# A change to a kernel

A Trainium2 kernel in Tile. Each change is traced through the code before it is run; then its result is given, and at the end why.

## The inputs

From the reference program:

~~~python
D_MODEL = 1024
BATCH = 1
SEQ = 128
DEPTH = 2
DEC_BATCH = 1
DEC_SEQ = 512
PAST_LEN = 128
GRID_W = 64
ROPE_THETA = 10000.0
Q_BLOCK = 128
EPS = 1e-6
N_EVEN = (DEPTH + 1) // 2
N_ODD = DEPTH // 2
MLA_HEADS = 8
MLA_Q_LORA = 384
MLA_KV_LORA = 256
MLA_NOPE = 64
MLA_ROPE = 32
MLA_V = 64
MLA_W = MLA_HEADS * MLA_V
GQA_HEADS = 8
GQA_KV_HEADS = 2
GQA_HD = 64
GQA_W = GQA_HEADS * GQA_HD
MLSTM_HEADS = 4
MLSTM_HD = 128
MLSTM_CHUNK = 64
MLSTM_W = MLSTM_HEADS * MLSTM_HD
F_BIAS_OFFSET = 3.0
DIFF_HEADS = 4
DIFF_QK = 64
DIFF_V = 128
DIFF_W = DIFF_HEADS * DIFF_V
MIX_W = MLA_W + GQA_W
EVEN_SPLITS = (MLA_Q_LORA, MLA_KV_LORA, MLA_ROPE, MLA_W,
               GQA_HEADS * GQA_HD, GQA_KV_HEADS * GQA_HD, GQA_KV_HEADS * GQA_HD, GQA_W)
ODD_SPLITS = (MLSTM_W, MLSTM_W, MLSTM_W, MLSTM_W, 4 * MLSTM_HEADS, MLSTM_W,
              DIFF_HEADS * 2 * DIFF_QK, DIFF_HEADS * 2 * DIFF_QK, DIFF_HEADS * DIFF_V, DIFF_W)
EVEN_IN = sum(EVEN_SPLITS)
ODD_IN = sum(ODD_SPLITS)
~~~

The reference program's inputs, by name, type and shape:

~~~text
x_prompt: float32 [1, 128, 1024]
x_sample: float32 [1, 512, 1024]
cache_mla_ckv: float32 [1, 1, 128, 256]
cache_mla_krope: float32 [1, 1, 128, 32]
cache_gqa_k: float32 [1, 1, 128, 2, 64]
cache_gqa_v: float32 [1, 1, 128, 2, 64]
state_mlstm_C: float32 [1, 1, 2, 4, 128, 128]
state_mlstm_n: float32 [1, 1, 2, 4, 128]
state_mlstm_m: float32 [1, 1, 2, 4]
cache_diff_k: float32 [1, 1, 128, 4, 128]
cache_diff_v: float32 [1, 1, 128, 4, 128]
c: float32 [1, 1024]
c_ctx: float32 [1024]
e_norm_g: float32 [1, 1024]
e_ada_w: float32 [1, 1024, 3072]
e_ada_b: float32 [1, 3072]
e_w_in: float32 [1, 1024, 2464]
e_mla_qnorm_g: float32 [1, 384]
e_mla_w_uq: float32 [1, 384, 768]
e_mla_kvnorm_g: float32 [1, 256]
e_mla_w_ukv: float32 [1, 256, 1024]
e_gqa_qnorm_g: float32 [1, 64]
e_gqa_knorm_g: float32 [1, 64]
e_w_out: float32 [1, 1024, 1024]
o_norm_g: float32 [1, 1024]
o_ada_w: float32 [1, 1024, 3072]
o_ada_b: float32 [1, 3072]
o_w_in: float32 [1, 1024, 4624]
o_mlstm_gate_b: float32 [1, 16]
o_mlstm_norm_g: float32 [1, 512]
o_diff_lambda: float32 [1, 4, 64]
o_diff_norm_g: float32 [1, 128]
o_w_out: float32 [1, 1024, 1024]
final_norm_g: float32 [1024]
~~~

## The kernel

This version passes the check below. Parts that the changes do not touch are left out, as marked.

~~~python
import math
from contextlib import ExitStack, contextmanager
import numpy as np
import concourse.bacc as bacc
import concourse.bass as bass
import concourse.tile as tile
from concourse import mybir
F32 = mybir.dt.float32
F32R = mybir.dt.float32r
AF = mybir.ActivationFunctionType
ALU = mybir.AluOpType
AX = mybir.AxisListType
# ... lines 13 to 27 left out
class K:
# ... lines 29 to 53 left out
        raw = self.wp.tile([128, 1024], F32, tag="raw", name="raw", bufs=3)
# ... lines 55 to 80 left out
    def drain(self, toks, evac, lag=3):
        rest = []
        for t in toks:
            rest.append(evac(t))
            if len(rest) > lag and rest[-1 - lag]:
                rest[-1 - lag]()
        for f in rest[-lag:]:
# ... lines 88 to 138 left out
        at = next(k for k in reversed(range(len(now))) if now[k] is first) + 1
# ... lines 140 to 146 left out
            raw = to[i] if to else self.wp.tile([128, 1024], F32, tag="raw", name="raw", bufs=3)
# ... lines 148 to 150 left out
    def ada_cols(self, L, kk, pool, tag, bufs, raws=None, split=False):
        nc = self.nc
        raws = raws or self.ada_load(L, kk)
        ps = pool.tile([128, 1024 if tag == "tp" else 512], F32, tag=tag, name="ada", bufs=bufs)
        for kr in range(8):
            g = kr % 4
            nc.tensor.matmul(ps[32 * g:32 * g + 32, 0:256], lhsT=self.sc[:, kr, :], rhs=raws[kr // 4][:, kr % 4],
                             start=kr < 4, stop=kr >= 4, tile_position=(0, 32 * g))
        part = self.st.tile([128, 256], F32, tag="adap", name="adap", bufs=1)
        nc.scalar.copy(part, ps[:, 0:256])
        def rest():
            for i in range(2):
                nc.tensor.transpose(ps[:, 256 + 128 * i:384 + 128 * i], part[:, i * 128:i * 128 + 128], self.ident)
            red = self.st.tile([128, 2, 2], F32, tag="adar", name="adar", bufs=2)
            nc.vector.tensor_reduce(out=red, in_=ps[:, 256:512].rearrange("p (i g j) -> p i j g", i=2, g=4)[:, :, 0:2],
                                    axis=AX.X, op=ALU.add)
            vg, vs, vc = (V_EG, V_EBS, V_EBC) if L == "e" else (V_OG, V_OBS, V_OBC)
            G, S = self.GS[L]
            nc.vector.tensor_scalar(out=S[:, kk, :], in0=red[:, 0], scalar1=self.cols[:, vs + kk:vs + kk + 1],
                                    scalar2=None, op0=ALU.add)
            t = self.st.tile([128, 2], F32, tag="adat", name="adat", bufs=2)
            nc.vector.tensor_scalar(out=t, in0=red[:, 1], scalar1=self.cols[:, vc + kk:vc + kk + 1],
                                    scalar2=1.0, op0=ALU.add, op1=ALU.add)
            nc.vector.tensor_scalar(out=G[:, kk, :], in0=t, scalar1=self.cols[:, vg + kk:vg + kk + 1],
                                    scalar2=None, op0=ALU.mult)
        if split:
            return rest
        rest()
    def ada_gate_part(self, L, kk, pool, tag, bufs):
        nc = self.nc
        raw = self.wp.tile([128, 1024], F32, tag="raw", name="raw", bufs=3)
        rv = raw.rearrange("p (a b) -> p a b", a=8)
        nc.sync.dma_start(rv, self.A[L + "ada_g"][kk])
        ps = pool.tile([128, 512], F32, tag=tag, name="gps", bufs=bufs)
# ... lines 185 to 191 left out
        bias = self.st.tile([128, 256], F32, tag="gbias", name="gbias", bufs=1)
        nc.sync.dma_start(bias, self.A[L + "ada_bg"])
        ps = pool.tile([128, 512], F32, tag=tag, name="gsum", bufs=bufs)
# ... lines 195 to 205 left out
    def run(self):
        tc, nc, A = self.tc, self.nc, self.A
        with ExitStack() as es:
            main = es.enter_context(tc.tile_pool(name="main", bufs=1))
# ... lines 210 to 214 left out
            self.C = tc.alloc_tile_pool(name="C", bufs=1, side="right", reuse_waits="tile")
# ... lines 216 to 245 left out
    def even(self):
        tc, nc, A, O = self.tc, self.nc, self.A, self.O
        ident = self.ident
        pool = lambda name, side, **k: tc.alloc_tile_pool(name=name, bufs=1, side=side, reuse_waits="tile", **k)
# ... lines 250 to 253 left out
        L = pool("L", "right")
        ps = pool("psE", None, space=PSUM)
# ... lines 256 to 268 left out
        ps = pool("psA", None, space=PSUM)
        self.prep_ps = lambda: ps.tile([128, 512], F32, tag="pr", name="qtp", bufs=1)
# ... lines 271 to 279 left out
    def even_linear(self, E, EM, H, L, ps):
# ... lines 281 to 288 left out
        xT = self.st.tile([128, 8, 640], F32, tag="ogx", name="xT", bufs=1)
# ... lines 290 to 304 left out
        R = self.st.tile([128, 640], F32, tag="sq", name="R", bufs=1)
# ... lines 306 to 329 left out
        def cols(kk):
            if 0 < kk < 7:
                ada.append(self.ada_load("e", kk + 1, raws[kk + 1]))
            fin[kk] = self.ada_cols("e", kk, ps, ("ada1", "tp")[kk % 2], 1, ada[kk], True)
# ... lines 334 to 383 left out
        cq = self.st.tile([128, 2, 3, 640], F32R, tag="ogx", name="cqT", bufs=1)
        cqT = [cq[:, 0], cq[:, 1]]
        def evA(t, acc):
            u = L.tile([128, 512], F32, tag="u", name="u1", bufs=4)[:, 0:416]
            nc.scalar.copy(u, acc)
            def rest():
                r = self.rsqrt(self.sumsq(u[:, 0:384], 1, 384), 1, 384)
                nc.vector.scalar_tensor_tensor(out=u[:, 0:384], in0=u[:, 0:384], scalar=r,
                                               in1=self.rows[:, R_QN:R_QN + 384], op0=ALU.mult, op1=ALU.mult)
                if t == 0:
                    nc.scalar.dma_start(O["krope"], u[:, 384:416])
                else:
                    v = u[:, 384:416].rearrange("p (h w) -> p h w", h=1)
                    self.rope(v, v, *ropeA(t), 1, 32, L)
                tp = ps.tile([128, 1024], F32, tag="tp", name="tp", bufs=1) if t % 2 else \
                    ps.tile([128, 512], F32, tag="ada1", name="tp", bufs=1)
                for k in range(3):
                    nc.tensor.transpose(tp[:, k * 128:k * 128 + 128], u[:, k * 128:k * 128 + 128], ident)
                nc.tensor.transpose(tp[0:32, 384:512], u[:, 384:416], ident)
                s = slice(t * 128, t * 128 + 128)
                v = tp[:, 0:384].rearrange("p (k t) -> p k t", k=3)
                self.split_psum(cqT[0][:, :, s], cqT[1][:, :, s], v)
                k0 = kcol(t)
                self.split_psum(krT[0][:, k0:k0 + 128], krT[1][:, k0:k0 + 128], tp[0:32, 384:512])
            return rest
# ... lines 409 to 423 left out
        def evB(t, acc):
# ... lines 425 to 428 left out
            def rest():
                r = self.rsqrt(self.sumsq(u[:, 0:256], 1, 256), 1, 256)
                nc.vector.scalar_tensor_tensor(out=u[:, 0:256], in0=u[:, 0:256], scalar=r,
                                               in1=self.rows[:, R_KVN:R_KVN + 256], op0=ALU.mult, op1=ALU.mult)
                r2 = self.rsqrt(self.sumsq(u[:, 256:384], 2, 64), 2, 64)
                kt = L.tile([128, 2, 64], F32, tag="kt", name="kt", bufs=1)
                nc.vector.tensor_tensor(out=kt, in0=u[:, 256:384].rearrange("p (h w) -> p h w", h=2),
                                        in1=r2[:, :, None].to_broadcast([128, 2, 64]), op=ALU.mult)
                nc.vector.tensor_tensor(out=kt, in0=kt,
                                        in1=self.rows[:, None, R_GK:R_GK + 64].to_broadcast([128, 2, 64]), op=ALU.mult)
                kk = u[:, 256:512].rearrange("p (h j w) -> p h j w", h=2, j=2)
                if t == 0:
                    nc.scalar.dma_start(O["ckv"], u[:, 0:256])
                    nc.scalar.dma_start(O["gk"], kt.rearrange("p h w -> p (h w)"))
                    nc.scalar.dma_start(O["gv"], vb)
                    nc.vector.tensor_copy(kk, kt[:, :, None, :].to_broadcast([128, 2, 2, 64]))
                else:
                    self.rope(kk, kt, *ropeB(t), 2, 64, L, dup=True)
                tp = ps.tile([128, 1024], F32, tag="tp", name="tp", bufs=1) if t % 2 else \
                    ps.tile([128, 512], F32, tag="ada1", name="tp", bufs=1)
                for k in range(4):
                    nc.tensor.transpose(tp[:, k * 128:k * 128 + 128], u[:, k * 128:k * 128 + 128], ident)
                k0 = kcol(t)
                s = slice(k0, k0 + 128)
                two = lambda c: tp[:, c:c + 256].rearrange("p (k t) -> p k t", k=2)
                self.split_psum(ckT[0][:, :, s], ckT[1][:, :, s], two(0))
                self.split_psum(Kb_[:, 0:4:2, s], Kb_[:, 1:4:2, s], two(256))
            return rest
# ... lines 457 to 499 left out
        self.og = self.st.tile([128, 8, 640], F32, tag="ogx", name="og", bufs=1)
# ... lines 501 to 513 left out
    def scores(self, ps, passes, qcols, kcols, out=None):
# ... lines 515 to 540 left out
        return p
    def head_T(self, T, ps, p, k):
        tp = ps.tile([128, 512], F32, tag="t1", name="t1", bufs=2)
        for i in range(4):
            self.nc.tensor.transpose(tp[:, i * 128:i * 128 + 128], p[i][:, k * 128:k * 128 + 128], self.ident)
        pT = T.tile([128, 512], F32, tag="pT", name="pT", bufs=7)
        if k == 2:
            self.nc.vector.tensor_copy(pT, tp)
        else:
            self.nc.scalar.copy(pT, tp)
        return pT
    def head_PV(self, o, V, col, pT, k):
        for j in range(2):
            self.nc.tensor.matmul(o[64 * j:64 * j + 64, 0:256], lhsT=V[:, k, col:col + 64],
                                  rhs=pT[:, 256 * j:256 * j + 256], start=k == 0, stop=k == 4,
                                  tile_position=(0, 64 * j))
    def prompt_quad(self, T, ps, prep, V, cols, m):
        nc = self.nc
        passes = prep()
        yield
        s = ps.tile([128, 2, 512], F32, tag="s2", name="sp", bufs=2)[:, 0]
        for j in range(4):
            c = slice(128 * j, 128 * j + 128)
            for i, (q, k) in enumerate(passes(j)):
                nc.tensor.matmul(s[:, c], lhsT=q, rhs=k, start=i == 0, stop=i == len(passes(j)) - 1)
        nm = T.tile([128, 4], F32, tag="nm4", name="nm4", bufs=1)
        nc.vector.tensor_reduce(out=nm, in_=s.rearrange("p (a b) -> p a b", a=4), axis=AX.X, op=ALU.max, negate=True)
        p = T.tile([128, 4, 128], F32, tag="pp", name="pp", bufs=1)
        sm = T.tile([128, 4], F32, tag="sm4", name="sm4", bufs=1)
        for j in range(4):
            nc.scalar.activation(out=p[:, j], in_=s[:, 128 * j:128 * j + 128], func=AF.Exp, bias=nm[:, j:j + 1],
                                 accum_out=sm[:, j:j + 1])
        nc.vector.reciprocal(sm, sm)
        nc.gpsimd.tensor_tensor(out=p, in0=p, in1=sm[:, :, None].to_broadcast([128, 4, 128]), op=ALU.mult)
        yield
        tp = ps.tile([128, 512], F32, tag="t1", name="t1p", bufs=2)
        for j in range(4):
            nc.tensor.transpose(tp[:, j * 128:j * 128 + 128], p[:, j], self.ident)
        pT = T.tile([128, 512], F32, tag="pT", name="pTp", bufs=7)
        nc.vector.tensor_copy(pT, tp)
        yield
        o = ps.tile([128, 512], F32, tag="t1", name="op", bufs=2)
        for i in range(2):
            for j in range(2):
                h = 2 * i + j
                nc.tensor.matmul(o[64 * j:64 * j + 64, 128 * i:128 * i + 128], lhsT=V[:, 5, cols[h]:cols[h] + 64],
                                 rhs=pT[:, 128 * h:128 * h + 128], start=True, stop=True, tile_position=(0, 64 * j))
        g = self.og[:, m:m + 2, 0:128]
        nc.vector.tensor_tensor(out=g, in0=o[:, 0:256].rearrange("p (a b) -> p a b", a=2), in1=g, op=ALU.mult)
        yield
    def attention(self, T, ps, P, prep, V, cols, side, quads):
        nc = self.nc
        nh = len(cols)
        tiles = {}
        state = {"s": 0}
        def more_scores(upto):
            while state["s"] < min(upto, 4 * nh):
                h, i = divmod(state["s"], 4)
                tiles[h, i] = self.head_scores(T, ps, P[h], i)
                state["s"] += 1
        stages = (x for q in quads for x in q)
        more_scores(4)
        next(stages, None)
        next(stages, None)
        def values(h, pt):
            o = ps.tile([128, 512], F32, tag="o", name="o", bufs=1)
            for k in range(5):
                self.head_PV(o, V[h], cols[h], pt[k], k)
            r = slice(64 * (h % 2), 64 * (h % 2) + 64)
            for j in range(2):
                g = self.og[r, h // 2, 128 + 256 * j:384 + 256 * j]
                nc.vector.tensor_tensor(out=g, in0=o[64 * j:64 * j + 64, 0:256], in1=g, op=ALU.mult)
        last = None
        for h in range(nh):
            pt = []
            p = [tiles.pop((h, i)) for i in range(4)]
            for k in range(5):
                pt.append(self.head_T(T, ps, p, k))
                if k == 0 and h + 2 < nh:
                    prep(h + 2, P)
# ... lines 621 to 627 stand in the diff
            last = h, pt
        values(*last)
    def stack_q(self, T, ps, srcs, bufs=2):
        nc = self.nc
        tp = ps.tile([128, 2, 512], F32, tag="s2", name="qtp", bufs=2)
        v = tp.rearrange("p a b -> p (a b)")
        for t in range(5):
            nc.tensor.transpose(v[:, t * 128:t * 128 + 128], srcs[t], self.ident)
        out = []
        for j in range(2):
            q = T.tile([128, 640], F32R, tag=("qh", "ql")[j], name="q", bufs=bufs)
            src = v[64 * j:64 * j + 64, 0:640]
            nc.scalar.copy(q[0:64], src)
            nc.vector.tensor_tensor(out=q[64:128], in0=src, in1=q[0:64], op=ALU.subtract)
            out.append(q)
        return out
    def even_prep(self, T, qa, kn, Va, krT, Vb, Kb):
        nc = self.nc
        NR, RR, KR = (slice(0, 64), slice(64, 128)), (slice(64, 96), slice(32, 64)), (96, 128)
        Ka = [[T.tile([KR[s], 640], F32R, name=f"Ka{s}{i}") for i in range(2)] for s in range(2)]
        kp = [T.tile([128, 512], F32R, name=f"kp{i}") for i in range(2)]
        for i in range(2):
            nc.gpsimd.memset(Ka[1][i][0:32].bitcast(F32), 0.0)
            nc.gpsimd.memset(kp[i].bitcast(F32), 0.0)
            for s in range(2):
                nc.vector.tensor_copy(Ka[s][i][RR[s]], krT[i][:, 0:640])
                nc.vector.tensor_copy(kp[i][RR[s]].rearrange("p (a b c) -> p a b c", a=2, b=2)[:, :, s],
                                      krT[i][:, None, 640:768].to_broadcast([32, 2, 128]))
        def prep(h, P):
            tp = self.prep_ps()
            if h >= 8:
                if h % 2:
                    return
                m, g = (h - 8) // 2, (h - 8) // 4
                for t in range(4):
                    nc.tensor.transpose(tp[:, t * 128:t * 128 + 128], self.qb[:, t + 1, m * 128:m * 128 + 128], self.ident)
                for j in range(2):
                    q = T.tile([128, 512], F32R, tag=("qh", "ql")[j], name="q", bufs=2)
                    src = tp[64 * j:64 * j + 64]
                    nc.scalar.copy(q[0:64], src)
                    nc.vector.tensor_tensor(out=q[64:128], in0=src, in1=q[0:64], op=ALU.subtract)
                    P[h + j] = [(q, Kb[g][0], 128), (q, Kb[g][1], 128)]
                return
            e = h % 2
            kh, kl = Ka[e]
            src = kn[NR[e], h // 2, 0:640]
            nc.vector.tensor_copy(kh[NR[e]], src)
            nc.gpsimd.tensor_tensor(out=kl[NR[e]], in0=src, in1=kh[NR[e]], op=ALU.subtract)
            c = h * 96 - 32 * e
            for t in range(4):
                nc.tensor.transpose(tp[:, t * 128:t * 128 + 128], qa[t + 1][:, c:c + 128], self.ident)
            qh = T.tile([128, 512], F32R, tag="qh", name="qh", bufs=2)
            ql = T.tile([128, 512], F32R, tag="ql", name="ql", bufs=2)
            self.split_psum(qh, ql, tp)
            P[h] = [(qh, kh, KR[e]), (qh, kl, KR[e]), (ql, kh, KR[e])]
        def prep_mla(m):
            def go():
                q = [T.tile([128, 512], F32R, tag=f"qp{i}", name="qp", bufs=1) for i in range(2)]
                tp = self.prep_ps()
                for j in range(4):
                    c = (4 * m + j) * 96 - 32 * (j % 2)
                    nc.tensor.transpose(tp[:, j * 128:j * 128 + 128], qa[0][:, c:c + 128], self.ident)
                self.split_psum(q[0], q[1], tp)
                for e in range(2):
                    v = lambda t: t[NR[e]].rearrange("p (a b c) -> p a b c", a=2, b=2)[:, :, e]
                    src = kn[NR[e], 2 * m:2 * m + 2, 640:768]
                    nc.vector.tensor_copy(v(kp[0]), src)
                    nc.gpsimd.tensor_tensor(out=v(kp[1]), in0=src, in1=v(kp[0]), op=ALU.subtract)
                def passes(j):
                    c, r = slice(128 * j, 128 * j + 128), slice(0, KR[j % 2])
                    return [(q[a][r, c], kp[b][r, c]) for a, b in ((0, 0), (0, 1), (1, 0))]
                return passes
            return go
        def prep_gqa(m):
            def go():
                q = T.tile([128, 512], F32R, tag="qp0", name="qp", bufs=1)
                tp = self.prep_ps()
                for j in range(2):
                    c = (2 * m + j) * 128
                    nc.tensor.transpose(tp[:, j * 128:j * 128 + 128], self.qb[:, 0, c:c + 128], self.ident)
                for j in range(2):
                    src = tp[64 * j:64 * j + 64, 0:256].rearrange("p (a c) -> p a c", a=2)
                    v = lambda r: q[r].rearrange("p (a b c) -> p a b c", a=2, b=2)[:, :, j]
                    nc.scalar.copy(v(slice(0, 64)), src)
                    nc.vector.tensor_tensor(out=v(slice(64, 128)), in0=src, in1=v(slice(0, 64)), op=ALU.subtract)
                return lambda j: [(q[:, 128 * j:128 * j + 128], Kb[m][i][:, 640:768]) for i in range(2)]
            return go
        return prep, prep_mla, prep_gqa
    def even_attention(self, T, ps, P, head, t, EM):
        prep, prep_mla, prep_gqa = head
        qa, kn, Va, krT, Vb, Kb = t
        quads = [self.prompt_quad(T, ps, prep_mla(m), Va, [64 * (4 * m + j) for j in range(4)], 2 * m) for m in range(2)]
# ... lines 720 to 728 stand in the diff
                self.sp = {}
            for i in ((0,), (1,), (2,), (3,), (), (4,), (5, 6), (7,))[h - 8]:
                self.ada_gate_part("e", i, ps, "pr", 1)
            if h >= 12:
                self.op_load("e_wO", 0, h - 12)
            if h == 15:
                self.ada_gate_row("e", ps, "pr", 1)
            if 9 <= h < 14:
                self.op_split(self.R, 0, h - 9)
        with self.pe_order():
            self.attention(T, ps, P, prep, [Va] * 8 + [Vb] * 8, [64 * h for h in range(8)] + [64 * (h // 4) for h in range(8)],
                           side, quads)
    def op_split(self, P, m, t):
        src = self.og[:, 4 * m:4 * m + 4, t * 128:t * 128 + 128]
        hi = P.tile([128, 4, 128], F32R, name=f"oh{m}{t}")
        lo = P.tile([128, 4, 128], F32R, name=f"ol{m}{t}")
        self.nc.scalar.copy(hi, src)
        self.nc.vector.tensor_tensor(out=lo, in0=src, in1=hi, op=ALU.subtract)
        self.sp[m, t] = (hi, lo)
    def op_load(self, W, c, i, early=False):
        self.ww = getattr(self, "ww", {})
        self.ww[c, i] = self.wload(self.A[W][c, i], 2, 512, *(() if early else (self.R, "r", 4)))
    def out_proj(self, W, L, order, gates, otmp, ps, after, tags, then=None):
        nc = self.nc
        self.ada_gate_bc(L, gates)
        acc = {t: ps.tile([128, 512], F32, tag=tags[t], name="acc", bufs=5 if tags[t] == "acc" else 1) for t in range(5)}
        def mm(c, t, m, a=0, b=512):
            for k in range(4 * m, 4 * m + 4):
                oh, ol = self.sp[m, t]
                wh, wl = self.ww[c, k // 2]
                self.mm3(acc[t][:, 0:b - a], oh[:, k % 4], ol[:, k % 4], wh[:, k % 2, a:b], wl[:, k % 2, a:b],
                         k == 4 * order[0], k == 4 * order[1] + 3)
        for t in range(5):
            mm(0, t, order[0])
        if order[0] == 0:
            self.op_rest()
        xt = self.xt
        for c in range(2):
            if c:
                for i in range(4):
                    self.op_load(W, 1, (2 * order[0] + i) % 4, i >= 2 and L == "o")
            for t in range(5):
                parts = [(0, 256), (256, 512)] if then and c and t == 4 else [(0, 512)]
                for i, (a, b) in enumerate(parts):
                    cs, n = slice(c * 512 + a, c * 512 + b), b - a
                    if c:
                        acc[t] = ps.tile([128, 512], F32, tag="acc", name="acc", bufs=5)
                        mm(1, t, order[0], a, b)
                    mm(c, t, order[1], a, b)
                    g = self.gate[:, 1 if t == 0 else 0]
                    tmp = otmp(t + i)[:, 0:n]
                    nc.vector.tensor_tensor(out=tmp, in0=acc[t][:, 0:n], in1=g[:, cs], op=ALU.mult)
                    eng = nc.gpsimd if L == "e" and c == 0 else nc.vector
                    eng.tensor_tensor(out=xt[:, t, cs], in0=xt[:, t, cs], in1=tmp, op=ALU.add)
                    junk = self.st.tile([128, 512], mybir.dt.bfloat16, tag="sq", name="junk", bufs=1)
                    nc.scalar.activation(out=junk[:, 0:n], in_=xt[:, t, cs], func=AF.Square,
                                         accum_out=self.sq2[:, c + i, t:t + 1])
                    if then:
                        then(c, t, xt[:, t], cs)
                    if c == 1:
                        ss = self.st.tile([128, 1], F32, tag="ssq", name="ssq", bufs=6)
                        nc.vector.tensor_tensor(out=ss, in0=ss_ if i else self.sq2[:, 0, t:t + 1],
                                                in1=self.sq2[:, 1 + i, t:t + 1], op=ALU.add)
                        ss_ = ss
                if c == 1:
                    after(t, xt[:, t], self.rsqrt(ss, 1, 1024))
    def odd(self):
        tc, nc, A, O = self.tc, self.nc, self.A, self.O
        with ExitStack() as es:
            M = es.enter_context(tc.tile_pool(name="M", bufs=1, reuse_waits="tile"))
            self.Hh = Hh = M.tile([128, 8, 640], F32R, tag="Hh1", name="Hh1", bufs=1)
            self.Hl = Hl = M.tile([128, 8, 640], F32R, tag="Hl1", name="Hl1", bufs=1)
            self.gt = M.tile([128, 5, 16], F32, name="gt")
            eP = ExitStack()
            ps = eP.enter_context(tc.tile_pool(name="psO", bufs=1, space=PSUM, reuse_waits="tile"))
            self.psO = ps
            with ExitStack() as e2:
                S = e2.enter_context(tc.tile_pool(name="S", bufs=1, reuse_waits="tile"))
                self.mid(S, ps)
            self.R.release()
# ... lines 809 to 827 left out
    def mid(self, S, ps):
# ... lines 829 to 854 left out
        def rest():
            for t in range(5):
                self.op_split(S, 1, t)
            self.xt = self.st.tile([128, 5, 1024], F32, tag="ogx", name="xt", bufs=1)
            for t in range(5):
                nc.sync.dma_start(self.xt[:, t], self.x_src(t))
        self.op_rest = rest
# ... lines 862 to 933 left out
        self.qk = self.st.tile([128, 8, 640], F32, tag="ogx", name="qk", bufs=1)
# ... lines 935 to 984 left out
    def diff(self, Y0, Y, ps):
# ... lines 986 to 989 left out
        def front(h, t, qs, ks):
            n, kc = (128, slice(640, 768)) if t == 0 else (640, slice(0, 640))
            pr = []
            for j in range(2):
                s = self.scores(ps, [(qs[j], ks[j][0], 128), (qs[j], ks[j][1], 128)],
                                slice(t * 128, t * 128 + 128), kc)
                pr.append(self.softexp(Y, s, n, 4))
                adv()
            (p1, r1), (p2, r2) = pr
# ... lines 999 to 1044 left out
    def mlstm_gates(self, X, D, ps):
# ... lines 1046 to 1061 left out
        R = []
# ... lines 1063 to 1136 left out
    def mlstm(self, D, ps):
# ... lines 1138 to 1145 left out
        X2 = tc.alloc_tile_pool(name="X2", bufs=1, side="right", reuse_waits="tile")
# ... lines 1147 to 1193 left out
    def final(self, M, D, ps):
# ... lines 1195 to 1199 left out
        R = self.R = tc.alloc_tile_pool(name="R2", bufs=1, side="right", reuse_waits="tile")
        def split(src, m, t, hi, lo):
# ... lines 1202 to 1204 left out
        for t in range(5):
            split(od[:, t].rearrange("p (h d) -> p h d", h=4), 1, t, R.tile([128, 4, 128], F32R, name=f"oh{t}"),
# ... lines 1207 to 1209 left out
        xt = self.xt = self.st.tile([128, 5, 1024], F32, tag="ogx", name="xt", bufs=1)
# ... lines 1211 to 1217 left out
        for t in range(5):
# ... lines 1219 to 1222 left out
            split(g, 0, t, os[:, t, 0], os[:, t, 1])
# ... lines 1224 to 1372 left out
def prep(I):
    I = {k: np.asarray(v) for k, v in I.items()}
    f = np.float32
    R = {}
# ... lines 1377 to 1403 left out
    cq, ckv, kr, ga, qb, kb, vb, gb = np.split(w, np.cumsum([384, 256, 32, 512, 512, 128, 128]), axis=1)
# ... lines 1405 to 1422 left out
    qm, km, vm, om, gt, zm, qd, kd, vd, gd = np.split(w, np.cumsum([512, 512, 512, 512, 16, 512, 512, 512, 512]), axis=1)
# ... lines 1424 to 1457 left out
~~~

## The check

Each version is built for the chip and then run in the instruction-level simulator with its race detector on. The run must end, and the outputs must be finite and agree with the reference within bounds. A version can fail by a data race, a semaphore race, a deadlock, NaN or inf, wrong values, a read of memory that it has not written, or a refusal by the build. The simulator fills memory that was never written with NaN and refuses most reads of bytes that still belong to an earlier tile. Tile gives a tile its slot at its first write; tiles of one tag take their slots in the order in which the code first writes them, while other ready work may be reordered; a deadlock over slots is found when the kernel is built. The race detector takes semaphore waits and drains, with what follows from them, as order. Queue order serves between TensorE's matmuls and transposes, except in the row-tile case below; on another engine it does not order a compute instruction's write after an earlier compute instruction's read, whatever the distance. It also counts as data races, when nothing orders them, two engines on one PSUM bank and 32-partition quadrant, reads included; two matmuls from different row tiles of one tiling mode into one bank and quadrant; and two Pool instructions in which different Q7 cores both read or both write the same 16 partitions, the cores being counted from each operand's start partition. A wait on an engine's compute instruction covers its earlier compute instructions. Most reads of SBUF or PSUM bytes last written under another tensor's name are refused, padding included.

## Change 1, to the kernel above

~~~diff
--- before.py
+++ after.py
@@ -621,7 +621,9 @@
                 if k == 1 and last:
                     values(*last)
                 if k == 2:
-                    side(h)
+                    rest = side(h)
+                if k == 3 and rest:
+                    rest()
                 if k in (3, 4):
                     next(stages, None)
                 more_scores(4 * h + 5 + 1 + min(k, 3) + (1 if k >= 4 else 0))
@@ -720,9 +722,7 @@
         quads += [self.prompt_quad(T, ps, prep_gqa(m), Vb, [64 * m] * 4, 4 + 2 * m) for m in range(2)]
         def side(h):
             if h < 8:
-                for i in ((0, 1), (2,), (3,), (4,), (5,), (), (6,), (7,))[h]:
-                    self.ada_cols("o", i, ps, "pr", 1)
-                return
+                return self.ada_cols("o", h, ps, "pr", 1, split=True)
             if h == 8:
                 EM.release()
                 self.R = self.tc.alloc_tile_pool(name="R1", bufs=1, side="right", reuse_waits="tile")
~~~

### Trace

1. Hunk 1 (`attention`): at `k == 2` the result of `side(h)` is kept as `rest`, and at `k == 3` it is called if truthy, after that trip's `head_T` and before `next(stages, None)`. Hunk 2 (`even_attention.side`): for `h < 8` the tuple of indices goes; one `ada_cols("o", h, ps, "pr", 1, split=True)` is made and its closure returned. Touched: PSUM tag `pr` (bufs=1), `adap` (bufs=1), `adar`, `adat` (bufs=2), `raw` (bufs=3), the `G` and `S` columns of "o".

2. Index coverage. The old tuple gave kk 0,1 | 2 | 3 | 4 | 5 | none | 6 | 7. The new form gives kk = h for h = 0..7. Each of the eight columns of `S[:, kk, :]` and `G[:, kk, :]` is still written once, the last at h=7, k=3. Nothing is left unwritten.

3. Is `rest` always bound, and is a stale closure called twice? `for k in range(5)` passes k=2 before k=3 for every h, so it is rebound each head. For h=8..15 `side` falls through its `if` statements to the end without a value, so `rest` is None and `if k == 3 and rest` skips. At h=8 the h=7 closure is replaced before k=3. With nh=16, the last trip h=15 also yields None.

4. Does anything else take `pr` between the halves? It has one slot, so a tile first written there would wait for the release of `ada`, while the ada transposes come later.
 h=0: k=0 calls `prep(2, P)`, whose `self.prep_ps()` takes `pr`; its transposes and `split_psum` are written before k=2. At k=2 `ada` takes `pr`, with eight matmuls and the scalar copy. Then come `more_scores(8)`, and at k=3 `head_T` (tag `t1`) and `rest()`. Only afterwards does `next(stages, None)` run.
 `head_scores` is not printed; its PSUM tag cannot be read here. `more_scores` between two parts of work on a `pr` tile is thus the one unseen call; nothing printed gives it `pr`.

5. Stages by hand: the two calls before the loop do quad 0's prep and scores. h=0 k=3 does its transposes into `t1`, k=4 its `op`. h=1 k=3 starts quad 1 with `prep()`, which takes `pr`. The line `rest()` stands above `next(stages, None)` in the same trip, so the last `pr` reader of `ada`, `tensor_reduce(out=red, ...)`, is already written. h=3 and h=5 start the GQA quads likewise, and h=7 k=3 only closes its `rest` before an exhausted or final stage. No cycle over this slot arises.

6. Other order cycles. TensorE order is now: ada matmuls, scores, `head_T` k=3, ada transposes. The transposes wait for `nc.scalar.copy(part, ...)`, which waits for the ada matmuls and, `part` having one slot, for the readers of the previous `part`, which are written earlier. The intervening `head_T` needs a `t1` slot, freed by earlier evacuations, and a `pT` slot of seven, of which none depends on ada. `pe_order` is left out; if it keeps written order, each wait points backwards in that order.

7. Buffers across the gap. `part` has one slot: written at k=2, read by two transposes at k=3; the next writer is h+1, k=2. Its first write must wait for those readers, which precede it. `raw` is read by the matmuls only, so the split itself does not hold its three slots longer. `red` and `t` live within `rest`.

8. PSUM rules. Ada matmuls use `tile_position=(0, 32 * g)`: same row tile, four column tiles. The Trainium skill's PSUM page makes a `first_mm` clear the bank's bits in the written quadrants only; kr<4 starts each quadrant and kr+4 adds, with the transposes still after all eight. Splitting does not put another matmul into this bank. Scalar reads columns 0:256 and TensorE then writes 256:512 of the same bank, which would be a bank collision if concurrent; the transposes read `part`, the copy's output, so a wait on that copy orders them. The reduce reads the transposes' output.

9. Late users. `EM.release()` and the allocation of `R1` come at h=8, k=2, after h=7's `rest()` at k=3. The first `pr` use after is `prep(9)` at h=7 k=0 (odd, returning after allocating an unwritten tile) and the gate part at h=8 k=2. Correction: `prep(9)` comes before h=7's ada, not after; being unwritten, it takes no slot either way.

10. Weighing: no fault found. The riskiest access is the `ada` tile held open in the single `pr` slot across `more_scores` and `head_T`; it is closed by `rest()` standing before `next(stages, None)`. The unseen `head_scores` and `pe_order` leave small doubt. The forecast is a pass.

Verdict before the run: it passes the check (chance of passing: 91 in 100).

### Result

The version passed the check. It also gave the right result on a Trainium2 chip.

## Why change 1 passed

A near version deadlocked:

~~~text
DeadlockException: Deadlock detected!
Tile gbias_7873 (needed by I-7874, InstDMACopy from kernel.py::193) is waiting for a slot of tag 'gbias' (without tag= or offset=, a tile's tag is its name) of pool 'main' (bufs=1); all of that tag's slots are held by gbias_4413.
Tile xt_4557 (needed by I-4558, InstDMACopy from kernel.py::860) is waiting for a slot of tag 'ogx' of pool 'main' (bufs=1); all of that tag's slots are held by og_1633.
Tile raw_2819 (needed by I-2820, InstDMACopy from kernel.py::148) is waiting for a slot of tag 'raw' (without tag= or offset=, a tile's tag is its name) of pool 'main' (bufs=3); all of that tag's slots are held by raw_2662, raw_2664, raw_2817.
[cut]
~~~

From that version to this one:

~~~diff
--- before.py
+++ after.py
@@ -623,5 +623,5 @@
                 if k == 2:
                     rest = side(h)
-                if k == 4 and rest:
+                if k == 3 and rest:
                     rest()
                 if k in (3, 4):
~~~

The tightest place is tag `pr`, which has one slot. `ada_cols("o", h, ps, "pr", 1, split=True)` fills it at `k == 2`, and it is free only after `rest()` has written the two transposes and the `tensor_reduce`. In the same head, `next(stages, None)` at `k == 3` can start a new quad: at h=1, 3 and 5 it resumes into `prep()`, whose `self.prep_ps()` tile is another `pr` tile written by TensorE. In this version `rest()` stands above that call, so the last reader of `ada` is written before the next tenant.

In the near version `if k == 4 and rest:` puts h=1's closure after quad 1's prep. Those prep transposes need the slot, while the ada transposes that free it come later in TensorE order; the block runs under `self.pe_order()`, whose body is left out. The message is cut, and its printed part does not name `pr`. Its waits on `gbias`, `ogx` and `raw` are likely downstream: `raw_2819` fits later ada loads whose matmuls cannot run. The deciding rules are the single slot with the order of the calls, given by the code, and a TensorE order kept as written, which `pe_order` is taken to pin. The only differing line is that test of `k`.

The trace in hindsight. The forecast was right, by the true cause: step 5 decided it, placing `rest()` above `next(stages, None)` at h=1, 3 and 5.

Step 9 is false in "The first `pr` use after is `prep(9)` at h=7 k=0". Its correction moves `prep(9)` before the h=7 ada, which leaves the gate part at h=8 k=2 as the first use, and that is not so either. The next `pr` writer is `prep(10)` at h=8, k=0: `prep(h + 2, P)` with an even head, writing four transposes, ahead of the gate part at k=2. The outcome is unaffected, since h=7's `rest()` precedes it.

Steps 4, 6 and 10 left `head_scores` and `pe_order` open because their bodies are not printed; the clean build and run settle that neither makes a cycle here. The chip run also gave the right result.

To carry over. When work on a single-slot PSUM tile is split into a start and a deferred finish, list every generator step and call between the halves that first writes a tile of that tag, and check that the finish is written before it, above all where TensorE order is pinned.
